# A change to a kernel

A Trainium2 kernel in raw Bass. Each change is traced through the code before it is run; then its result is given, and at the end why.

## The inputs

From the reference program:

~~~python
D_MODEL = 1024
BATCH = 1
SEQ = 1024
DEPTH = 1
PLE_DIM = 256
D_POOL = D_MODEL // 2
POOL_WINDOWS = (2, 4, 8, 16)
N_POOL_GROUPS = len(POOL_WINDOWS)
POOL_GROUP_DIM = D_POOL // N_POOL_GROUPS
SB_HEADS = 8
SB_HEAD_DIM = 64
D_SB = SB_HEADS * SB_HEAD_DIM
Q_BLOCK = 128
D_FF = ((8 * D_MODEL // 3 + 255) // 256) * 256
D_IN = D_POOL + 3 * D_SB + 2 * D_MODEL
RMS_EPS = 1e-6
A_HEADS = 8
A_HEAD_DIM = 64
A_WIDTH = A_HEADS * A_HEAD_DIM
DECAY_LORA = 64
ICLR_LORA = 64
DECAY_SCALE = 0.6065306597
GN_EPS = 64e-5
B_HEADS = 8
QK_NOPE_DIM = 64
QK_ROPE_DIM = 32
V_HEAD_DIM = 64
Q_LORA_RANK = 256
KV_LORA_RANK = 128
B_WIDTH = B_HEADS * V_HEAD_DIM
ROPE_THETA = 10000.0
NORM_EPS = 1e-6
N_BRANCHES = 2
SHIFT_COLS = 3 * A_WIDTH + DECAY_LORA + ICLR_LORA
IN_COLS = SHIFT_COLS + A_WIDTH + Q_LORA_RANK + KV_LORA_RANK + QK_ROPE_DIM + B_WIDTH + N_BRANCHES * D_MODEL
_drawn_inputs = setup_inputs
def setup_inputs(seed=0):
    out = dict(first_inputs(seed))
    for name, value in second_inputs(seed + 1).items():
        if name != "x":
            out[name + "_2"] = value
    return out
def setup_inputs(seed=0):
    import zlib
    import numpy as np
    out = dict(_drawn_inputs(seed))
    spreads = {}
    factors = {'pool_scale': 3.754,
     'norm_ple': 8.0,
     'b_gate_2': 8.0,
     'k_k_2': 48.2,
     'gn_bias_2': 57.728,
     'g_q_2': 8.0,
     'g_kv_2': 7.702,
     'w0_2': 3.371,
     'w_decay_up_2': 6.325,
     'w_iclr_up_2': 2.88,
     'k_a_2': 8.0,
     'gn_gain_2': 8.0}
    for name, (base, spread) in spreads.items():
        noise = np.random.default_rng([zlib.crc32(name.encode()), seed]).standard_normal(out[name].shape)
        drawn = base * np.exp(spread * noise) if base else spread * noise
        out[name] = __import__('jax').numpy.asarray(drawn.astype(out[name].dtype))
    for name, factor in factors.items():
        out[name] = (out[name] * factor).astype(out[name].dtype)
    return out
~~~

## The kernel

This version passes the check below. Parts that the changes do not touch are left out, as marked.

~~~python
from contextlib import ExitStack
import numpy as np
import concourse.bass as bass
from concourse import mybir
F32 = mybir.dt.float32
F32R = mybir.dt.float32r
I32 = mybir.dt.int32
ACT = mybir.ActivationFunctionType
ALU = mybir.AluOpType
AX = mybir.AxisListType
P = 128
D = 1024
S = 1024
HALF = 512
KT = D // P
SUB = 8
NEG = -2.0 ** 100
EPS = 1e-6
POOL_GROUPS = 4
WINDOWS = (2, 4, 8, 16)
PAIRS = 4
# ... lines 22 to 24 left out
FF_CHUNKS = (8, 8, 6)
# ... lines 26 to 37 left out
CONST = {}
# ... lines 39 to 44 left out
    CONST[_name] = (_at, _at + _width)
# ... lines 46 to 55 left out
BLK = {"pool": 0}
TILE = {"pool": 0}
def _stage(name, after, blocks, tiles):
    BLK[name] = BLK[after] + blocks
# ... lines 60 to 74 left out
    def sem(self, name):
        if name not in self.sems:
            self.sems[name] = self.ctx.enter_context(self.nc.semaphore(name))
        return self.sems[name]
    def at(self, name, offset, shape, dt=F32):
        return self.nc.alloc_sbuf_tensor_at(name, [P, *shape], dt, offset=offset)
def layout(nc, ctx):
    k = Core(nc, ctx)
    kb = 1024
    W = 16512
    K = W + 24 * kb
    H = K + 10 * kb
    X = H + 64 * kb
    C = X + 32 * kb
    V = C + 64 * kb
    k.w_raw = k.at("w_raw", W, [2, SUB, P])
    k.w_hi = k.at("w_hi", W + 8 * kb, [2, SUB, P], F32R)
    k.w_lo = k.at("w_lo", W + 16 * kb, [2, SUB, P], F32R)
    k.const = k.at("const", K, [N_CONST])
    k.vec = k.at("vec", V + 12 * kb, [N_VEC])
    k.one = k.at("one", V + 12 * kb + 4 * N_VEC, [1])
    k.h_hi = k.at("h_hi", H, [KT, S], F32R)
    k.h_lo = k.at("h_lo", H + 32 * kb, [KT, S], F32R)
    k.x = k.at("x_res", X, [KT, S])
    k.inv = k.at("inv", V, [S])
    k.tmp0 = k.at("tmp0", V + 4 * kb, [S])
    k.tmp1 = k.at("tmp1", V + 8 * kb, [S])
    k.tmp = [k.tmp0, k.tmp1]
    k.sq = [k.tmp0, k.tmp1]
    k.sq_ple = [k.at(f"sq_ple{n}", C + (16 + 4 * n) * kb, [S]) for n in range(2)]
    k.sq_next = [k.at(f"sq_next{n}", C + (44 + 4 * n) * kb, [S]) for n in range(2)]
    k.sumsq_next = k.at("sumsq_next", C + 40 * kb, [S])
    k.p_proj = k.at("p_proj", C + 24 * kb, [4, S])
    k.std_x1 = k.at("std_x1", C + 8 * kb, [S])
    k.std_again = k.at("std_again", C + 32 * kb, [S])
# ... lines 110 to 118 stand in the diff
    k.yb_lo = k.at("yb_lo", C + 48 * kb, [4, S], F32R)
    k.sb_q = [k.at(f"sb_q{h}", X + 4 * h * kb, [S]) for h in range(2)]
    k.sb_k = k.at("sb_k", X + 8 * kb, [S])
    k.sb_v = k.at("sb_v", X + 12 * kb, [KT, P])
    k.sb_a = k.at("sb_a", X + 16 * kb, [2 * S])
    k.sb_f = k.at("sb_f", X + 24 * kb, [2 * S])
    k.sb_vt = k.at("sb_vt", V + 4 * kb, [S])
    k.sb_o = k.at("sb_o", V + 4 * kb, [KT, P])
    k.sb_at = k.at("sb_at", V + 8 * kb, [2, HALF])
    k.merged = k.at("merged", X, [KT, S])
    k.x_again = k.at("x_again", C, [KT, S])
    k.hid_hi = k.at("hid_hi", C, [SUB, S], F32R)
    k.hid_lo = k.at("hid_lo", C + 32 * kb, [SUB, S], F32R)
    k.p_raw = k.at("p_raw", C + 16 * kb, [2, S])
    k.p_hi = k.at("p_hi", C, [2, S], F32R)
    k.p_lo = k.at("p_lo", C + 8 * kb, [2, S], F32R)
    k.cq_hi = k.at("cq_hi", X, [2, S], F32R)
    k.cq_lo = k.at("cq_lo", X + 8 * kb, [2, S], F32R)
    k.ckv_hi = k.at("ckv_hi", X + 16 * kb, [1, S], F32R)
    k.ckv_lo = k.at("ckv_lo", X + 20 * kb, [1, S], F32R)
    k.trig = k.at("trig", X + 24 * kb, [S])
    k.inv_q = k.at("inv_q", X + 28 * kb, [S])
# ... lines 141 to 161 left out
    k.ident_r = k.at("ident_r", free + 192, [P], F32R)
    k.sb_mask_r = k.at("sb_mask_r", free + 192 + 512, [P], F32R)
    k.mla_mask_r = k.at("mla_mask_r", K + 4 * N_CONST + 32 + 512, [P], F32R)
# ... lines 165 to 167 left out
    at = X + 3 * 4128
# ... lines 169 to 185 left out
    at = C + 12 * kb
# ... lines 187 to 195 left out
    k.back = [k.at(f"back{n}", at, [S]) for n, at in enumerate([X + 4 * n * kb for n in (0, 1, 2, 5, 6)] + [C, C + 4 * kb])]
    k.yb2_hi, k.yb2_lo, k.ya2_hi, k.ya2_lo = (k.at(name, H + 16 * n * kb, [PAIRS, S], F32R)
                                              for n, name in enumerate(("yb2_hi", "yb2_lo", "ya2_hi", "ya2_lo")))
    k.x1_again = k.at("x1_again", C, [KT, S])
    k.dps = nc.alloc_psum_tensor("dps", [P, 2, S], F32)
    k.aps = nc.alloc_psum_tensor("aps", [P, 4, HALF], F32)
    return k
def const(k, name, lo=0, hi=P):
    a, b = CONST[name]
    return k.const[lo:hi, a:b]
def vec(k, name, n):
    return k.vec[:, bass.ds(n + VEC[name], 1)] if not isinstance(n, int) else k.vec[:, VEC[name] + n:VEC[name] + n + 1]
# ... lines 208 to 215 stand in the diff
        if ready is not None:
            pe.wait_ge(k.sem(ready[0]), ready[1] + t + 1)
        for n, (w, x) in enumerate(((k.w_hi, rhs_hi), (k.w_hi, rhs_lo), (k.w_lo, rhs_hi))):
            for h in range(2):
                mm = k.nc.tensor.matmul(k.dps[0:rows, pair, h * HALF:(h + 1) * HALF], w[:, slot, sub + t, 0:rows],
                                        x(t)[:, h * HALF:(h + 1) * HALF],
                                        start=first and t == 0 and n == 0, stop=last and t == n_k - 1 and n == 2)
        if freed is not None and t < n_k - 1:
            mm.then_inc(k.sem(freed), 1)
    if done is not None:
# ... lines 226 to 232 stand in the diff
        w, x = ((k.w_hi, k.h_hi), (k.w_hi, k.h_lo), (k.w_lo, k.h_hi))[n % 6 // 2]
        mm = k.nc.tensor.matmul(k.dps[:, pair, h * HALF:(h + 1) * HALF], w[:, slot, t, :], x[:, t, h * HALF:(h + 1) * HALF],
                                start=n < 2, stop=n >= 6 * KT - 2, skip_group_check=True)
    if hi == 6 * KT:
        mm.then_inc(k.sem(done), 1)
def stat(k, pe, norm):
    pe.wait_ge(k.sem("sumsq_done"), KT * (norm + 1) + 2)
    for h in range(2):
        mm = k.nc.tensor.matmul(k.aps[:, h, :], const(k, "mean"), k.sumsq[:, h * HALF:(h + 1) * HALF],
                                start=True, stop=True)
    mm.then_inc(k.sem("stat_done"), 1)
def fixed_wait(k, act):
    act.wait_ge(k.sem("vec_loaded"), 16)
def gain_of(k, gain, n):
    return k.gain_next[:, n:n + 1] if gain == "next" else vec(k, gain, n)
def split_act(k, act, n, gain=None, src=None):
    src = k.x if src is None else src
    scale = 1.0 if gain is None else gain_of(k, gain, n)
    if not isinstance(n, int):
        fixed_wait(k, act)
    k.nc.scalar.activation(one(k.h_hi, n), one(src, n), ACT.Copy, scale=scale).then_inc(k.sem("h_hi_done"), 1)
def split_dve(k, dve, fill, n, gain=None, src=None):
    src = k.x if src is None else src
    dve.wait_ge(k.sem("h_hi_done"), n + (KT * fill + 1))
    if gain is None:
        ins = k.nc.vector.tensor_tensor(one(k.h_lo, n), one(src, n), one(k.h_hi, n).bitcast(F32), ALU.subtract)
    else:
        ins = k.nc.vector.scalar_tensor_tensor(one(k.h_lo, n), one(src, n), gain_of(k, gain, n),
                                               one(k.h_hi, n).bitcast(F32), ALU.mult, ALU.subtract)
    ins.then_inc(k.sem("h_lo_done"), 1)
def square_wait(k, act, norm, n):
    act.wait_ge(k.sem("sumsq_done"), n + (KT * norm + 1))
def square_act(k, act, norm, n, sq, waited=False):
# ... lines 266 to 269 left out
    k.nc.scalar.activation(sq, one(k.x, n), ACT.Square).then_inc(k.sem("sq_done"), 1)
def sumsq_begin(k, dve, norm):
    if norm:
        dve.wait_ge(k.sem("stat_done"), norm)
    k.nc.vector.memset(k.sumsq[:, :], 0.0).then_inc(k.sem("sumsq_zero"), 1)
    dve.wait_ge(k.sem("sumsq_zero"), norm + 1)
def sumsq_dve(k, dve, norm, n, sq):
    dve.wait_ge(k.sem("sumsq_done"), n + (KT * norm + 2))
    dve.wait_ge(k.sem("sq_done"), n + (KT * norm + 1))
    k.nc.vector.tensor_tensor(k.sumsq[:, :], k.sumsq[:, :], sq, ALU.add).then_inc(k.sem("sumsq_done"), 1)
def inv_act(k, act, norm):
    act.wait_ge(k.sem("stat_done"), norm + 1)
    k.nc.scalar.activation(k.std[:, :], k.aps[:, 0:2, :].rearrange("p a b -> p (a b)"), ACT.Sqrt,
                           bias=EPS).then_inc(k.sem("std_done"), 1)
def inv_dve(k, dve, norm):
    dve.wait_ge(k.sem("std_done"), norm + 1)
    k.nc.vector.reciprocal(k.inv[:, :], k.std[:, :]).then_inc(k.sem("inv_done"), 1)
# ... lines 287 to 356 stand in the diff
HALVES = [(0,), (1,), (2,), (3,), (0, 1), (2, 3), (0, 1), (2, 3)]
HALVES += [(0, 1), (2, 3), (0, 1), (2, 3), (0,), (1,), (2,), (3,)]
PREV = [max((v for v in range(u) if set(HALVES[v]) & set(HALVES[u])), default=None) for u in range(N_UNITS)]
TURNS = [(u, first, min(4, b + 1 - first)) for u, (h, b) in enumerate(UNITS) for first in range(0, b + 1, 4)]
N_TURNS = len(TURNS)
UNIT_END = [max(g for g, t in enumerate(TURNS) if t[0] == u) for u in range(N_UNITS)]
HEAD_END = [max(g for g, t in enumerate(TURNS) if UNITS[t[0]][0] == h) for h in range(2)]
def turned_after(s):
    upto = lambda s: s - (3 if s < N_UNITS and UNITS[s][1] < SMALL else 2) if s >= 0 else -1
    done = max([upto(r) for r in range(s)], default=-1)
    return range(max(done, -1) + 1, upto(s) + 1)
def sb_part(t, u):
    return t[:, HALVES[u][0] * HALF:HALVES[u][0] * HALF + (UNITS[u][1] + 1) * P]
def unit_turns(u):
    return [g for g, t in enumerate(TURNS) if t[0] == u]
# ... lines 372 to 377 left out
def sb_pe(k, pe):
    pe.wait_ge(k.sem("sb_pad_done"), 1)
    pe.wait_ge(k.sem("masks_done"), 3)
# ... lines 381 to 387 left out
        mm = k.nc.tensor.transpose(k.aps[:, b // 4, b % 4 * P:(b % 4 + 1) * P], k.sb_o[:, b, :], const(k, "ident"))
    mm.then_inc(k.sem("sb_ot_done"), 1)
def sb_pair_pe(k, pe, i, before):
    mul, ident = k.nc.tensor.matmul, const(k, "ident")
    blk, use = i * 4 + BLK["sb"], i * 2 + TILE["sb"] // 2
    branch = (lambda t: one(k.ya_hi, i), lambda t: one(k.ya_lo, i), 1)
    part = (rows(k.h_hi), rows(k.h_lo), KT)
# ... lines 395 to 399 left out
    if before is None:
# ... lines 401 to 404 left out
        pe.wait_ge(k.sem("pool_lo_done"), POOL_GROUPS)
# ... lines 406 to 413 left out
    def scores(u):
# ... lines 415 to 421 left out
        for lo in range(0, (b + 1) * P, HALF):
            hi = min(lo + HALF, (b + 1) * P)
# ... lines 424 to 427 left out
    def turn(g):
        u, first, n = TURNS[g]
# ... lines 430 to 435 left out
    def values(g):
        u, first, n = TURNS[g]
# ... lines 438 to 469 left out
def sb_result_dve(k, dve, i):
    dve.wait_ge(k.sem("sb_yb_hi_done"), i + 1)
    k.nc.vector.tensor_tensor(one(k.yb_lo, i), k.aps[:, 0:2, :].rearrange("p a b -> p (a b)"), one(k.yb_hi, i).bitcast(F32),
                              ALU.subtract).then_inc(k.sem("sb_y_done"), 1)
def sb_pair_dve(k, dve, i, before):
    v = k.nc.vector
    blk = i * 4 + BLK["sb"]
    n_v, n_q, n_k = (1, 2, 3) if before is None else (2, 3, 4)
    def branch():
        dve.wait_ge(k.sem("sb_ya_hi_done"), i + 1)
        v.scalar_tensor_tensor(one(k.ya_lo, i), k.dps[:, 1, :], vec(k, "pool_scale", i), one(k.ya_hi, i).bitcast(F32),
                               ALU.mult, ALU.subtract).then_inc(k.sem("pair1_out"), 1)
    if before is not None:
        branch()
# ... lines 484 to 489 stand in the diff
    ins.then_inc(k.sem("pair1_out"), 1)
    dve.wait_ge(k.sem("blk_done"), blk + n_k)
    for t, done in ((slice(0, HALF), "sb_k_done"), (slice(HALF, S), "pair0_out")):
        v.tensor_tensor(k.sb_k[:, t], k.dps[:, 0, t], k.inv[:, t], ALU.mult).then_inc(k.sem(done), 1)
    if before is None:
        branch()
    for u in range(N_UNITS):
        fail, a, w = sb_part(k.sb_f, u), sb_part(k.sb_a, u), (UNITS[u][1] + 1) * P
        n = i * N_UNITS + (u + 1)
        back = fail[:, ::-1]
        dve.wait_ge(k.sem("sb_f_done"), n)
        v.tensor_tensor_scan(back, back, k.zero[:, 0:1].to_broadcast([P, w]), 1.0, ALU.mult, ALU.add).then_inc(k.sem("sb_scan_done"), 1)
# ... lines 502 to 509 left out
def sb_result_act(k, act, i):
    act.wait_ge(k.sem("sb_ot_done"), i + 1)
    fixed_wait(k, act)
    k.nc.scalar.activation(one(k.yb_hi, i), k.aps[:, 0:2, :].rearrange("p a b -> p (a b)"), ACT.Copy).then_inc(k.sem("sb_yb_hi_done"), 1)
def sb_pair_act(k, act, i, before):
    a = k.nc.scalar
    def copy(g):
        u, first, n = TURNS[g]
# ... lines 518 to 520 left out
        a.activation(k.sb_at[:, g % 2, 0:n * P], sb_turned(k, g)[:, 0:n * P], ACT.Copy).then_inc(k.sem("sb_at_done"), 1)
    def take(h):
        act.wait_ge(k.sem("sb_pv_done"), i * N_TURNS + (HEAD_END[h] + 1))
        a.activation(k.sb_o[:, :, h * HD:(h + 1) * HD], sb_sums(k, h).rearrange("p (a b) -> p a b", a=KT), ACT.Copy).then_inc(k.sem("sb_o_done"), 1)
    def branch(n):
        act.wait_ge(k.sem("blk_done"), i * 4 + (BLK["sb"] + n))
        fixed_wait(k, act)
        a.activation(one(k.ya_hi, i), k.dps[:, 1, :], ACT.Copy, scale=vec(k, "pool_scale", i)).then_inc(k.sem("sb_ya_hi_done"), 1)
# ... lines 529 to 532 left out
    a.activation(k.sb_v[:, :, :].rearrange("p a b -> p (a b)"), k.aps[:, 2:4, :].rearrange("p a b -> p (a b)"),
                 ACT.Copy).then_inc(k.sem("sb_v_done"), 1)
# ... lines 535 to 560 left out
def merge_pe(k, pe, blk0, use0, ready=None):
    def gates(i, j):
        blk, use = i * 6 + (blk0 + 3 * j), [i * 4 + (use0[g] + 2 * j) for g in range(2)]
# ... lines 564 to 566 left out
        blk, use = i * 6 + (blk0 + 3 * j), [i * 4 + (use0[g] + 2 * j) for g in range(2)]
# ... lines 568 to 571 left out
    else:
        pe.wait_ge(k.sem(ready[0]), ready[1])
# ... lines 574 to 580 left out
def merge_dve(k, dve, blk0, use0):
    v = k.nc.vector
    def gates(i, j):
        blk = i * 6 + (blk0 + 3 * j)
        for g in range(2):
            dve.wait_ge(k.sem("blk_done"), blk + (g + 1))
            v.tensor_tensor(k.tmp[g][:, :], k.dps[:, g, :], k.inv[:, :], ALU.mult).then_inc(k.sem(f"pair{g}_out"), 1)
    def branches(i, j):
        n, blk, use = i * 2 + j, i * 6 + (blk0 + 3 * j), [i * 4 + (use0[g] + 2 * j) for g in range(2)]
# ... lines 590 to 592 left out
        dve.wait_ge(k.sem("blk_done"), blk + 3)
# ... lines 594 to 597 left out
        v.tensor_tensor(one(k.merged, n), one(k.merged, n), k.tmp1[:, :], ALU.add).then_inc(k.sem("merged_done"), 1)
# ... lines 599 to 607 left out
        split_dve(k, dve, 1, n, src=k.merged)
    branches(KT // 2 - 1, 1)
    split_dve(k, dve, 1, KT - 1, src=k.merged)
def merge_act(k, act, use0, bias):
    with act.Fori(0, KT // 2) as i:
        for j in range(2):
            for g in range(2):
                act.wait_ge(k.sem(f"pair{g}_out"), i * 4 + (use0[g] + 2 * j + 2))
# ... lines 616 to 620 left out
    act.wait_ge(k.sem("blk_done"), blk_end)
    for n in range(KT):
        act.wait_ge(k.sem("merged_done"), KT * call + n + 1)
        split_act(k, act, n, src=k.merged)
# ... lines 625 to 627 left out
        split_dve(k, dve, fill, n, src=k.merged)
def out_pe(k, pe):
    def tile(i, j, freed=None):
        dense(k, pe, i * 2 + (BLK["out"] + j), j, 0, rows(k.h_hi), rows(k.h_lo), KT, j, i + TILE["out"] // 2, "blk_done",
              ready=("h_lo_done", KT) if j == 0 else None, freed=freed)
# ... lines 633 to 637 left out
def out_dve(k, dve):
# ... lines 639 to 641 left out
    def add(i, j):
        n = i * 2 + j
        dve.wait_ge(k.sem("blk_done"), i * 2 + (BLK["out"] + j + 1))
        v.tensor_tensor(one(k.x, n), k.dps[:, j, :], one(k.x_again, n), ALU.add).then_inc(k.sem(f"pair{j}_out"), 1)
# ... lines 646 to 657 left out
def out_act(k, act, x_t):
    merged_split_act(k, act, BLK["out"] - 1, 0)
    act.wait_ge(k.sem("blk_done"), BLK["out"])
    act.dma_start(k.x_again[:, :, :], x_t).then_inc(k.sem("x_again_loaded"), 16)
    def square(i, j):
        act.wait_ge(k.sem(f"pair{j}_out"), i + (TILE["out"] // 2 + 2))
# ... lines 664 to 671 left out
    act.wait_ge(k.sem("blk_done"), BLK["ffn"])
# ... lines 673 to 677 left out
    before, blk, tile = 0, BLK["ffn"], TILE["ffn"]
    for c, n in enumerate(FF_CHUNKS):
        yield c, n, before, blk, tile, blk + 2 * n, tile + 2 * n
        before, blk, tile = before + n, blk + 2 * n + KT, tile + 2 * n + KT
def ffn_pe(k, pe):
    for c, n_f, before, blk, tile, blk_d, tile_d in ffn_places():
        def gate(i, ready=None):
            dense(k, pe, i * 2 + blk, 0, 0, rows(k.h_hi), rows(k.h_lo), KT, 0, i + tile // 2, "blk_done", ready=ready)
        def up(i):
            dense(k, pe, i * 2 + (blk + 1), 1, 0, rows(k.h_hi), rows(k.h_lo), KT, 1, i + tile // 2, "blk_done")
# ... lines 688 to 694 left out
        with pe.Fori(0, KT // 2) as i:
            for j in range(2):
                dense(k, pe, i * 2 + (blk_d + j), j, 0, rows(k.hid_hi), rows(k.hid_lo), n_f, j, i + tile_d // 2, "blk_done",
                      ready=("hid_lo_done", before) if j == 0 else None)
def ffn_dve(k, dve):
    v = k.nc.vector
    for c, n_f, before, blk, tile, blk_d, tile_d in ffn_places():
        with dve.Fori(0, n_f) as i:
            dve.wait_ge(k.sem("blk_done"), i * 2 + (blk + 1))
            v.tensor_tensor(k.tmp0[:, :], k.dps[:, 0, :], k.inv[:, :], ALU.mult).then_inc(k.sem("pair0_out"), 1)
            dve.wait_ge(k.sem("blk_done"), i * 2 + (blk + 2))
            v.tensor_tensor(k.tmp1[:, :], k.dps[:, 1, :], k.inv[:, :], ALU.mult).then_inc(k.sem("pair1_out"), 1)
# ... lines 707 to 710 left out
            v.tensor_tensor(one(k.hid_lo, i), k.tmp1[:, :], one(k.hid_hi, i).bitcast(F32), ALU.subtract).then_inc(k.sem("hid_lo_done"), 1)
            dve.wait_ge(k.sem("hid_lo_done"), i + (before + 1))
        last = c == len(FF_CHUNKS) - 1
        if last:
            sumsq_begin(k, dve, 2)
        with dve.Fori(0, KT // 2) as i:
            for j in range(2):
                n = i * 2 + j
                dve.wait_ge(k.sem("blk_done"), i * 2 + (blk_d + j + 1))
                v.tensor_tensor(one(k.x, n), k.dps[:, j, :], one(k.x, n), ALU.add).then_inc(k.sem(f"pair{j}_out"), 1)
# ... lines 721 to 723 left out
def ffn_act(k, act):
    a = k.nc.scalar
    for c, n_f, before, blk, tile, blk_d, tile_d in ffn_places():
        with act.Fori(0, n_f) as i:
# ... lines 728 to 731 left out
            a.activation(one(k.hid_hi, i), k.tmp1[:, :], ACT.Copy).then_inc(k.sem("hid_hi_done"), 1)
        if c == len(FF_CHUNKS) - 1:
            with act.Fori(0, KT // 2) as i:
                for j in range(2):
                    act.wait_ge(k.sem(f"pair{j}_out"), i + (tile_d // 2 + 2))
                    square_wait(k, act, 2, i * 2 + j)
                    split_act(k, act, i * 2 + j, "norm_ple")
                    square_act(k, act, 2, i * 2 + j, k.sq[j][:, :], waited=True)
GATE_AT = (0, 2, 3, 4, 5, 7, 8, 9)
PROJ_AT = (1, 6)
def ple_pe(k, pe):
    b, use = BLK["ple"], TILE["ple"] // 2
    for n in range(KT):
        dense(k, pe, b + GATE_AT[n], GATE_AT[n] % 2, 0, rows(k.h_hi), rows(k.h_lo), KT, 0, use + n, "blk_done",
              ready=("h_lo_done", 3 * KT) if n == 0 else None, freed="ple_h_free" if n == KT - 1 else None)
# ... lines 747 to 753 left out
def ple_dve(k, dve):
# ... lines 755 to 758 left out
    for t in range(2):
        dve.wait_ge(k.sem("p_hi_done"), t + 1)
        v.tensor_tensor(k.p_lo[:, t, :], k.p_raw[:, t, :], k.p_hi[:, t, :].bitcast(F32), ALU.subtract).then_inc(k.sem("p_lo_done"), 1)
# ... lines 762 to 764 left out
    def gate(n):
        dve.wait_ge(k.sem("blk_done"), b + GATE_AT[n] + 1)
        v.tensor_tensor(k.tmp[n % 2][:, :], k.dps[:, 0, :], k.inv[:, :], ALU.mult).then_inc(k.sem("pair0_out"), 1)
# ... lines 768 to 771 left out
        v.tensor_tensor(k.x[:, n, :], k.x[:, n, :], k.tmp[n % 2][:, :], ALU.add).then_inc(k.sem("ple_x_done"), 1)
    def sums(n):
# ... lines 774 to 776 left out
        v.tensor_tensor(k.sumsq_next[:, :], k.sumsq_next[:, :], k.sq_next[n % 2][:, :], ALU.add).then_inc(k.sem("sumsq_next_done"), 1)
# ... lines 778 to 785 left out
def ple_act(k, act, p_t, x1_t, pos_t):
    a = k.nc.scalar
    b, use = BLK["ple"], TILE["ple"] // 2
    act.wait_ge(k.sem("blk_done"), b)
    act.dma_start(k.p_raw[:, :, :], p_t).then_inc(k.sem("p_loaded"), 16)
    act.wait_ge(k.sem("p_loaded"), 16)
    for t in range(2):
        a.activation(k.p_hi[:, t, :], k.p_raw[:, t, :], ACT.Copy).then_inc(k.sem("p_hi_done"), 1)
    inv_act(k, act, 2)
    def keep(n):
# ... lines 796 to 798 left out
            act.wait_ge(k.sem("blk_done"), b + PROJ_AT[n // 4] + 1)
        if n >= 4:
            act.wait_ge(k.sem("ple_x_done"), n - 3)
        a.activation(k.p_proj[:, n % 4, :], k.dps[:, 1, :], ACT.Copy).then_inc(k.sem("pair1_out"), 1)
# ... lines 803 to 826 left out
    act.wait_ge(k.sem("blk_done"), BLK["mla"])
# ... lines 828 to 873 left out
def latent_dve(k, dve):
# ... lines 875 to 893 left out
    dve.wait_ge(k.sem("blk_done"), BLK["mla"] + 1)
# ... lines 895 to 897 left out
        dve.wait_ge(k.sem("blk_done"), BLK["mla"] + n + 2)
        v.tensor_tensor(k.latent[:, (n + 2) % 3, :], k.dps[:, pair, :], k.inv[:, :], ALU.mult).then_inc(k.sem(f"pair{pair}_out"), 1)
    def low(n, out, gain, at):
        dve.wait_ge(k.sem("latent_hi_done"), n)
        hi, lo = (k.ckv_hi, k.ckv_lo) if gain == "g_kv" else (k.cq_hi, k.cq_lo)
# ... lines 903 to 945 left out
GROUPS = [(b, g, min(4, b + 1 - g)) for b in range(KT) for g in range(0, b + 1, 4)]
# ... lines 947 to 960 left out
    dve.wait_ge(k.sem("blk_done"), mla_block(i))
# ... lines 962 to 968 left out
def mla_pair_pe(k, pe, i, end):
    mul, ident = k.nc.tensor.matmul, const(k, "ident")
    for h in range(2):
        def scores(b):
# ... lines 973 to 976 left out
            for lo in range(0, (b + 1) * P, HALF):
                hi = min(lo + HALF, (b + 1) * P)
# ... lines 979 to 983 left out
        def turn(g):
            b, first, n = GROUPS[g]
# ... lines 986 to 992 left out
        def values(g):
            b, first, n = GROUPS[g]
# ... lines 995 to 1008 left out
            mm = k.nc.tensor.transpose(k.dps[:, 1, b * HD:(b + 1) * HD], k.mla_vt[HD:P, b * P:(b + 1) * P], const(k, "ident", HD, P)[:, HD:P])
# ... lines 1010 to 1051 left out
        dve.wait_ge(k.sem("blk_done"), mla_block(i) + 1)
# ... lines 1053 to 1111 left out
        self.sem, self.names = sem, names
# ... lines 1113 to 1122 left out
Y_COPIES = Steps("rw_y_copy", ["y", "sq", "std"])
# ... lines 1124 to 1129 left out
GATE_PAIR = (1, 1, 0, 1)
# ... lines 1131 to 1140 left out
    def at(self, steps, name):
        n = len(steps.names)
        return self.i * (2 * n) + (self.g * n + steps.names.index(name) + 1)
# ... lines 1144 to 1172 left out
def rw_pair_pe(k, pe, i, before):
    mul = k.nc.tensor.matmul
    blk, use0, use1 = rw_block(i), i * RW_USES + (RW_USE0 + 1), i * RW_USES + RW_USE1
# ... lines 1176 to 1188 left out
    first, last = Half(k, i, 0), Half(k, i, 1)
# ... lines 1190 to 1193 left out
def rw_half_pe(k, pe, u, before, tiles):
# ... lines 1195 to 1198 left out
    def fill(n):
        nonlocal filled
        for at in range(filled, min(filled + n, 6 * KT * len(tiles))):
            lo = at % (6 * KT)
            dense_part(k, pe, *tiles[at // (6 * KT)], "blk_done", lo, lo + 1)
# ... lines 1204 to 1210 left out
    def turned(name, lhs):
        ident = const(k, "pair_ident")
# ... lines 1213 to 1279 left out
        at = slice(c % 2 * HD, (c % 2 + 1) * HD)
# ... lines 1281 to 1297 left out
def rw_result_pe(k, pe, u, name):
    src, wait = {"mean": (flat(k.half["y"]), (Y_COPIES, "y")), "var": (k.rw_out[:, u.g, :], (Y_COPIES, "sq"))}[name]
    u.wait(pe, *wait)
    k.nc.tensor.matmul(k.aps[:, 3, :], const(k, "headsum"), src, start=True, stop=True).then_inc(k.sem("rw_y_product"), 1)
def rw_dve(k, dve):
    v = k.nc.vector
    dve.wait_ge(k.sem("yb_spilled"), 16)
    for n in range(3):
        zeroed = v.memset(k.rw_pad[n][:, 0:1], 0.0)
    zeroed.then_inc(k.sem("rw_zeroed"), 1)
    dve.wait_ge(k.sem("rw_zeroed"), 1)
    dve.wait_ge(k.sem("blk_done"), BLK["rwkv"] + 2)
# ... lines 1310 to 1316 left out
    for step in Y_VALUES.names + ["gated"]:
# ... lines 1318 to 1327 left out
def rw_pair_dve(k, dve, i, before):
    v = k.nc.vector
    blk, use = rw_block(i), (i * RW_USES + (RW_USE0 + 1), i * RW_USES + RW_USE1)
    def take(n, seq, pair, nth):
        dve.wait_ge(k.sem("blk_done"), blk + (n + 1))
        v.tensor_tensor(seq, k.dps[:, pair, :], k.inv[:, :], ALU.mult).then_inc(k.sem(f"pair{pair}_out"), 1)
        dve.wait_ge(k.sem(f"pair{pair}_out"), use[pair] + (nth + 2))
# ... lines 1335 to 1344 left out
    for h in range(2):
        t = slice(h * HALF, (h + 1) * HALF)
        v.tensor_tensor_scan(k.rw_l[:, t], const(k, "reset"), k.rw_sg[:, t], 0.0, ALU.mult, ALU.add).then_inc(k.sem("rw_l_done"), 1)
    dve.wait_ge(k.sem("rw_l_done"), i * 2 + 2)
    v.tensor_tensor(k.rw_sg[:, :], k.rw_l[:, :], k.rw_sg[:, :], ALU.subtract).then_inc(k.sem("rw_lp_done"), 1)
    dve.wait_ge(k.sem("rw_kk_root_done"), i + 1)
    dve.wait_ge(k.sem("pair1_out"), use[1] + 3)
    v.tensor_scalar(k.rw_e[:, :], k.rw_b[:, :], -1.0, vec(k, "k_a", i), ALU.add, ALU.mult).then_inc(k.sem("rw_rate_done"), 1)
# ... lines 1353 to 1356 left out
    for n, step in enumerate(steps):
        step().then_inc(k.sem("rw_unit_done"), 1)
        dve.wait_ge(k.sem("rw_unit_done"), i * 4 + (n + 1))
    dve.wait_ge(k.sem("rw_rate_done"), i + 1)
    v.scalar_tensor_tensor(k.rw_k, k.rw_e[:, :], 1.0, k.rw_k, ALU.add, ALU.mult).then_inc(k.sem("rw_in_done"), 1)
    dve.wait_ge(k.sem("rw_in_done"), i + 1)
    dve.wait_ge(k.sem("rw_s_zero"), i + 1)
    first, last = Half(k, i, 0), Half(k, i, 1)
# ... lines 1365 to 1374 left out
def rw_ahead_dve(k, dve, u, steps):
# ... lines 1376 to 1380 left out
    mul = lambda name, x, y: v.tensor_tensor(out[name], x, y, ALU.mult)
# ... lines 1382 to 1405 left out
def rw_half_dve(k, dve, u, before):
# ... lines 1407 to 1411 left out
    def result_step():
        if before is not None:
            step = next(rest, None)
# ... lines 1415 to 1425 left out
    for first, which, out, part in (("lt", "lev0_t", "xt", "xt_part"), ("l", "lev0", "xm", "x_part")):
        u.wait(dve, PRODUCTS, first)
        mask(out, first, which).then_inc(made, 1)
        u.wait(dve, VALUES, part)
        v.tensor_tensor(m[out][:, :, :], masked(k, "pair_ident"), m[out][:, :, :], ALU.subtract).then_inc(made, 1)
# ... lines 1431 to 1434 left out
    for l in LEVEL_STEPS:
# ... lines 1436 to 1438 left out
        for n, out in (("x", "xm"), ("xt", "xt")):
            if (n, l) != ("x", LEVELS):
                u.wait(dve, PRODUCTS, f"{n}{l}")
                v.tensor_tensor(m[out][:, :, :], m[out][:, :, :], taken(f"{n}{l}"), ALU.subtract).then_inc(made, 1)
# ... lines 1443 to 1445 left out
def rw_chunks_dve(k, dve, u):
# ... lines 1447 to 1452 left out
    for c in range(NC):
        at = slice(c % 2 * HD, (c % 2 + 1) * HD)
        u.wait(dve, PRODUCTS, f"w1s{c}")
        v.scalar_tensor_tensor(m["u"][:, c, :], k.aps[:, 0, at], -1.0, m["u0"][:, c, :], ALU.mult, ALU.subtract).then_inc(made, 1)
# ... lines 1457 to 1461 left out
        v.scalar_tensor_tensor(out, m["s"][:, c, :], pc, k.aps[:, 1, at], ALU.mult, ALU.add).then_inc(made, 1)
def rw_result_dve(k, dve, u, step):
# ... lines 1464 to 1466 left out
    if step == "centred":
        u.wait(dve, Y_PRODUCTS, "mean")
        v.scalar_tensor_tensor(y[:, :], k.aps[:, 3, :], -1.0 / HD, flat(k.half["y"]), ALU.mult, ALU.add).then_inc(made, 1)
    elif step.startswith("rstd"):
        part = slice(int(step[-1]) * P, (int(step[-1]) + 1) * P)
        u.wait(dve, Y_COPIES, "std")
        v.reciprocal(k.rw_rstd[:, part], k.rw_rstd[:, part]).then_inc(made, 1)
# ... lines 1474 to 1476 left out
    elif step == "gained":
        u.wait(dve, Y_VALUES, "normed")
        v.tensor_scalar(y[:, :], y[:, :], vec(k, "gn_gain", u.i), vec(k, "gn_bias", u.i), ALU.mult, ALU.add).then_inc(made, 1)
    elif step == "summed":
        u.wait(dve, Y_VALUES, "gained")
        v.tensor_tensor(y[:, :], y[:, :], flat(k.ahead["rkv"][u.g]), ALU.add).then_inc(made, 1)
# ... lines 1483 to 1487 left out
def rw_act(k, act, w_up, branches, gates):
# ... lines 1489 to 1497 left out
    last = Half(k, PAIRS - 1, 1)
    for step in ("sq", "std"):
        rw_result_act(k, act, last, step)
    act.wait_ge(k.sem("rw_gated"), 2 * PAIRS)
    a.activation(k.ya2_hi[:, PAIRS - 1, :], k.rw_out[:, :, :].rearrange("p a b -> p (a b)"), ACT.Copy).then_inc(k.sem("branch_hi_done"), 1)
    gate_load(k, act, 0, 1, gates)
def rw_pair_act(k, act, i, before, w_up, branches, gates):
# ... lines 1505 to 1522 left out
    first, last = Half(k, i, 0), Half(k, i, 1)
# ... lines 1524 to 1530 left out
def rw_exps_act(k, act, u):
    a = k.nc.scalar
    for n, (src, sign) in enumerate(((k.rw_l, -1), (k.rw_sg, -1), (k.rw_l, 1))):
        a.activation(k.rw_t[n][:, :], src[:, u.tokens], ACT.Exp, scale=sign * DECAY).then_inc(k.sem("rw_exps"), 1)
# ... lines 1535 to 1537 left out
def rw_gate_act(k, act, u, n, gates):
    pair = GATE_PAIR[n]
    act.wait_ge(k.sem("blk_done"), rw_block(u.i) + (GATE_BLOCK[n] + 1))
# ... lines 1541 to 1546 left out
    k.nc.scalar.activation(k.gate_out[:, :], k.dps[:, pair, :], ACT.Copy).then_inc(k.sem(f"pair{pair}_out"), 1)
    act.wait_ge(k.sem(f"pair{pair}_out"), u.i * RW_USES + ((RW_USE0 + 1, RW_USE1)[pair] + GATE_USE[n] + 2))
# ... lines 1549 to 1551 left out
def rw_half_act(k, act, u, before, after, branches, gates):
# ... lines 1553 to 1555 left out
    def copy(name):
        u.wait(act, PRODUCTS, name)
        a.activation(flat(m[name]), bank(k, name), ACT.Copy).then_inc(k.sem("rw_copy"), 1)
# ... lines 1559 to 1588 left out
def rw_result_act(k, act, u, step):
    a = k.nc.scalar
    done = k.sem("rw_y_copy")
    if step == "y":
        u.wait(act, Y_PRODUCTS, "y")
        a.activation(flat(k.half["y"]), k.aps[:, 3, :], ACT.Copy).then_inc(done, 1)
# ... lines 1595 to 1604 left out
def back_tile(k, n):
    hi, lo = (k.yb2_hi, k.yb2_lo) if n < PAIRS else (k.ya2_hi, k.ya2_lo)
# ... lines 1607 to 1616 left out
def back_act(k, act):
    act.wait_ge(k.sem("blk_done"), BLK["merge2"])
    for n in range(BACK):
        act.wait_ge(k.sem(f"branch_loaded{n}"), 16)
        k.nc.scalar.activation(back_tile(k, n)[0], k.back[n][:, :], ACT.Copy).then_inc(k.sem("branch_hi_done"), 1)
def back_pool(k, pool):
    for n in range(BACK):
        hi, lo = back_tile(k, n)
        pool.wait_ge(k.sem("branch_hi_done"), n + 1)
        k.nc.gpsimd.tensor_tensor(lo, k.back[n][:, :], hi.bitcast(F32), ALU.subtract).then_inc(k.sem("branch_lo_done"), 1)
# ... lines 1627 to 1644 left out
def merge2_dve(k, dve):
    v = k.nc.vector
    def scale(n, g):
        dve.wait_ge(k.sem(f"gate{g}_loaded"), n * 16 + 16)
        v.tensor_tensor(k.tmp[g][:, :], k.tmp[g][:, :], k.inv[:, :], ALU.mult).then_inc(k.sem(f"gate{g}_scaled"), 1)
    for g in range(2):
        scale(0, g)
    def tile(n):
# ... lines 1653 to 1655 left out
        dve.wait_ge(k.sem("blk_done"), n + (BLK["merge2"] + 1))
# ... lines 1657 to 1659 left out
        v.tensor_tensor(one(k.merged, n), one(k.merged, n), k.tmp1[:, :], ALU.add).then_inc(k.sem("merged_done"), 1)
# ... lines 1661 to 1680 left out
def out2_pe(k, pe):
    with pe.Fori(0, KT // 2) as i:
        for j in range(2):
            dense(k, pe, i * 2 + (BLK["out2"] + j), j, 0, rows(k.h_hi), rows(k.h_lo), KT, j, i + OUT2_USE[j], "blk_done",
                  ready=("h_lo_done", 5 * KT) if j == 0 else None)
    stat(k, pe, 4)
def out2_act(k, act, x1_t, std_t):
    act.wait_ge(k.sem("blk_done"), BLK["out2"])
# ... lines 1689 to 1691 left out
    with act.Fori(0, KT // 2) as i:
        for j in range(2):
            act.wait_ge(k.sem(f"pair{j}_out"), i + (OUT2_USE[j] + 2))
            square_act(k, act, 4, i * 2 + j, k.sq[j][:, :])
    inv_act(k, act, 4)
def out2_dve(k, dve):
# ... lines 1698 to 1702 left out
    for n in range(KT):
        j = n % 2
        dve.wait_ge(k.sem("blk_done"), BLK["out2"] + n + 1)
        v.tensor_copy(k.x[:, n, :], k.dps[:, j, :]).then_inc(k.sem(f"pair{j}_out"), 1)
        sumsq_dve(k, dve, 4, n, k.sq[j][:, :])
# ... lines 1708 to 1716 left out
    inv_dve(k, dve, 4)
    for n in range(KT):
        v.scalar_tensor_tensor(k.x[:, n, :], k.x[:, n, :], vec(k, "g_post", n), k.inv[:, :], ALU.mult,
                               ALU.mult).then_inc(k.sem("post_done"), 1)
        dve.wait_ge(k.sem("x1_again_done"), n + 1)
        dve.wait_ge(k.sem("post_done"), n + 1)
        v.tensor_tensor(k.x1_again[:, n, :], k.x1_again[:, n, :], k.x[:, n, :], ALU.add).then_inc(k.sem("result_done"), 1)
def store_sync(k, sp, out):
    for n in range(KT):
        sp.wait_ge(k.sem("result_done"), n + 1)
        sp.dma_start(out[:, n, :], k.x1_again[:, n, :]).then_inc(k.sem("stored"), 16)
    sp.wait_ge(k.sem("stored"), KT * 16)
# ... lines 1729 to 1738 stand in the diff
    g.memset(k.one[:, :], 1.0).then_inc(k.sem("one_done"), 1)
    pool.wait_ge(k.sem("one_done"), 1)
    ones = k.one[:, 0:1].to_broadcast([P, SUB * P]).rearrange("p (a b) -> p a b", a=SUB)
    def split(i, s, first):
        pool.wait_ge(k.sem(f"w_loaded{s}"), i * 16 + 16)
# ... lines 1744 to 1753 stand in the diff
            split(i, s, False)
    back_pool(k, pool)
    with pool.Fori(stop, n_blk // 2) as i:
        for s in range(2):
            split(i, s, False)
def program(nc, ctx, t, n_blk, out):
    k = layout(nc, ctx)
    block = ctx.enter_context(nc.Block())
    @block.sync
    def _(sp):
        sp.dma_start(k.vec[:, :], t["vec"]).then_inc(k.sem("vec_loaded"), 16)
        stream_sync(k, sp, t["w_stream"], n_blk, t["const"])
        store_sync(k, sp, out)
# ... lines 1767 to 1770 left out
    def _(pe):
        pool_pe(k, pe)
        sb_pe(k, pe)
        merge_pe(k, pe, BLK["merge"], (TILE["merge"] // 2,) * 2)
# ... lines 1775 to 1854 left out
        b, at = np.zeros((P, SUB, P), np.float32), 0
# ... lines 1856 to 1867 left out
        for part in (*projections, branch) if g == 0 else (branch, *projections):
# ... lines 1869 to 1930 left out
    arrays = {"x_t": np.ascontiguousarray(tiles(i["x"][0].T)), "p_t": np.ascontiguousarray(tiles(i["p"][0, 0].T)),
              "w_stream": stream(i), "vec": vectors(i), "const": constants(),
              "pos_t": np.ascontiguousarray(np.broadcast_to(i["positions_2"].astype(np.int32, copy=False), (P, S))),
              "w_up": np.ascontiguousarray(np.concatenate([i["w_decay_up_2"], i["w_iclr_up_2"]]).reshape(P, PAIRS, P).transpose(1, 0, 2))}
# ... lines 1935 to 1945 left out
~~~

## The check

Each version is built for the chip and then run in the instruction-level simulator with its race detector on. The run must end, and the outputs must be finite and agree with the reference within bounds. A version can fail by a data race, a semaphore race, a deadlock, NaN or inf, wrong values, a read of memory that it has not written, or a refusal by the build. The simulator fills memory that was never written with NaN and refuses most reads of bytes that still belong to an earlier tile.

## Change 1, to the kernel above

~~~diff
--- before.py
+++ after.py
@@ -110,9 +110,9 @@
     k.inv_again = k.at("inv_again", C + 36 * kb, [S])
     k.sumsq = k.at("sumsq", C + 56 * kb, [S])
     k.std = k.at("std", C + 60 * kb, [S])
-    k.u_pad = k.at("u_pad", X, [16 + S])
-    k.win = [k.at(f"win{n}", X + (n + 1) * 4160, [16 + S]) for n in range(2)]
-    k.pooled = k.at("pooled", X + 3 * 4160, [S])
+    k.u_pad = [k.at(f"u_pad{g}", C + 32 * kb + 4160 * g, [16 + S]) for g in range(POOL_GROUPS)]
+    k.win = [k.at(f"win{n}", X + 19 * kb + n * 4160, [16 + S]) for n in range(2)]
+    k.pooled = k.at("pooled", X + 28 * kb, [S])
     k.ya_hi = k.at("ya_hi", C, [4, S], F32R)
     k.ya_lo = k.at("ya_lo", C + 16 * kb, [4, S], F32R)
     k.yb_hi = k.at("yb_hi", C + 32 * kb, [4, S], F32R)
@@ -208,8 +208,8 @@
 def one(t, n):
     return t[:, n, :] if isinstance(n, int) else t[:, bass.ds(n, 1), :].rearrange("p a t -> p (a t)")
 def dense(k, pe, blk, slot, sub, rhs_hi, rhs_lo, n_k, pair, use, done, rows=P, ready=None,
-          first=True, last=True, freed=None):
-    pe.wait_ge(k.sem("w_split"), blk + 1)
+          first=True, last=True, split=2, freed=None):
+    pe.wait_ge(k.sem("w_split"), blk + split)
     if first:
         pe.wait_ge(k.sem(f"pair{pair}_out"), use + 1)
     for t in range(n_k):
@@ -226,7 +226,7 @@
         mm.then_inc(k.sem(done), 1)
 def dense_part(k, pe, blk, slot, pair, use, done, lo, hi):
     if lo == 0:
-        pe.wait_ge(k.sem("w_split"), blk + 1)
+        pe.wait_ge(k.sem("w_split"), blk + 2)
         pe.wait_ge(k.sem(f"pair{pair}_out"), use + 1)
     for n in range(lo, hi):
         t, h = n // 6, n % 2
@@ -287,70 +287,88 @@
     dve.wait_ge(k.sem("inv_done"), norm + 1)
 def rows(x):
     return lambda t: x[:, t, :]
+X_PARTS = ((0, 1), (1, 2), (2, 5), (5, 8))
 def entry_act(k, act, x_t):
-    for q in range(4):
-        act.dma_start(k.x[:, 2 * q:2 * q + 2, :], x_t[:, 2 * q:2 * q + 2, :]).then_inc(k.sem(f"x_loaded{q}"), 16)
+    for q, (lo, hi) in enumerate(X_PARTS):
+        act.dma_start(k.x[:, lo:hi, :], x_t[:, lo:hi, :]).then_inc(k.sem(f"x_loaded{q}"), 16)
     act.wait_ge(k.sem("vec_loaded"), 16)
+    for q, (lo, hi) in enumerate(X_PARTS):
+        act.wait_ge(k.sem(f"x_loaded{q}"), 16)
+        for n in range(lo, hi):
+            split_act(k, act, n, "norm_mix")
     for n in range(KT):
-        if n % 2 == 0:
-            act.wait_ge(k.sem(f"x_loaded{n // 2}"), 16)
-        split_act(k, act, n, "norm_mix")
         square_act(k, act, 0, n, k.sq[n % 2][:, :])
+def raw_act(k, act, g):
+    act.wait_ge(k.sem("blk_done"), BLK["pool"] + g + 1)
+    act.wait_ge(k.sem("u_zero"), 1)
+    k.nc.scalar.activation(k.u_pad[g][:, 16:], k.dps[:, g % 2, :], ACT.Copy).then_inc(k.sem(f"pair{g % 2}_out"), 1)
+def entry_dve(k, dve):
+    for g in range(POOL_GROUPS):
+        zeroed = k.nc.vector.memset(k.u_pad[g][:, 0:16], 0.0)
+    zeroed.then_inc(k.sem("u_zero"), 1)
+    dve.wait_ge(k.sem("vec_loaded"), 16)
+    for n in range(KT):
+        split_dve(k, dve, 0, n, "norm_mix")
+    sumsq_begin(k, dve, 0)
+    for n in range(KT):
+        sumsq_dve(k, dve, 0, n, k.sq[n % 2][:, :])
+    inv_dve(k, dve, 0)
+def pool_pe(k, pe):
+    later = lambda x: lambda t: x[:, t + 4, :]
+    dense(k, pe, BLK["pool"], 0, 0, rows(k.h_hi), rows(k.h_lo), 4, 0, 0, None, ready=("h_lo_done", 0), last=False, split=1)
+    dense(k, pe, BLK["pool"], 0, 4, later(k.h_hi), later(k.h_lo), 4, 0, 0, "blk_done", ready=("h_lo_done", 4), first=False)
+    for g in range(1, POOL_GROUPS):
+        dense(k, pe, BLK["pool"] + g, g % 2, 0, rows(k.h_hi), rows(k.h_lo), KT, g % 2, g // 2, "blk_done")
+        if g == 1:
+            pe.wait_ge(k.sem("const_loaded"), 16)
+            stat(k, pe, 0)
+def pool_dve(k, dve):
+    for g in range(POOL_GROUPS - 1):
+        pool_group_dve(k, dve, g)
+def pool_group_dve(k, dve, g):
+    v = k.nc.vector
+    w, u_pad, sums = WINDOWS[g], k.u_pad[g], sum(range(g + 1)) + g + 1
+    dve.wait_ge(k.sem("const_loaded"), 16)
+    dve.wait_ge(k.sem(f"pair{g % 2}_out"), g // 2 + 2)
+    v.tensor_tensor(u_pad[:, 16:], u_pad[:, 16:], k.inv[:, :], ALU.mult).then_inc(k.sem("win_done"), 1)
+    dve.wait_ge(k.sem("win_done"), sums)
+    src, reach, step = u_pad, 1, 1
+    while step < w:
+        dst = k.win[0] if src is not k.win[0] else k.win[1]
+        v.tensor_tensor(dst[:, reach:], src[:, reach:], src[:, reach - step:16 + S - step],
+                        ALU.add).then_inc(k.sem("win_done"), 1)
+        sums += 1
+        dve.wait_ge(k.sem("win_done"), sums)
+        src, step = dst, 2 * step
+        reach += step
+    if g:
+        dve.wait_ge(k.sem("pool_hi_done"), g)
+    a = CONST["pool_count"][0] + 16 * g
+    v.tensor_tensor(k.pooled[:, 0:16], src[:, 16:32], k.const[:, a:a + 16], ALU.mult).then_inc(k.sem("head_done"), 1)
+    v.scalar_tensor_tensor(k.pooled[:, 16:], src[:, 32:], 1.0 / w, u_pad[:, 32:], ALU.mult,
+                           ALU.subtract).then_inc(k.sem("body_done"), 1)
+    dve.wait_ge(k.sem("head_done"), g + 1)
+    v.tensor_tensor(k.pooled[:, 0:16], k.pooled[:, 0:16], u_pad[:, 16:32], ALU.subtract).then_inc(k.sem("pooled_done"), 1)
+    dve.wait_ge(k.sem("pool_hi_done"), g + 1)
+    v.tensor_tensor(k.ya_lo[:, g, :], k.pooled[:, :], k.ya_hi[:, g, :].bitcast(F32),
+                    ALU.subtract).then_inc(k.sem("pool_lo_done"), 1)
+def pool_act(k, act):
+    raw_act(k, act, 0)
+    raw_act(k, act, 1)
     inv_act(k, act, 0)
     act.wait_ge(k.sem("const_loaded"), 16)
     for out, name in ((k.ident_r, "ident"), (k.sb_mask_r, "sb_mask"), (k.mla_mask_r, "mla_mask")):
         k.nc.scalar.activation(out[:, :], const(k, name), ACT.Copy).then_inc(k.sem("masks_done"), 1)
-def entry_dve(k, dve):
-    dve.wait_ge(k.sem("vec_loaded"), 16)
-    sumsq_begin(k, dve, 0)
-    for n in range(KT):
-        split_dve(k, dve, 0, n, "norm_mix")
-        sumsq_dve(k, dve, 0, n, k.sq[n % 2][:, :])
-    inv_dve(k, dve, 0)
-def pool_pe(k, pe):
-    for g in range(POOL_GROUPS):
-        dense(k, pe, BLK["pool"] + g, g % 2, 0, rows(k.h_hi), rows(k.h_lo), KT, g % 2, g // 2, "blk_done",
-              ready=("h_lo_done", 0) if g == 0 else None)
+    raw_act(k, act, 2)
+    for g in range(POOL_GROUPS - 1):
+        pool_group_act(k, act, g)
         if g == 0:
-            pe.wait_ge(k.sem("const_loaded"), 16)
-            stat(k, pe, 0)
-def pool_dve(k, dve):
-    v = k.nc.vector
-    dve.wait_ge(k.sem("const_loaded"), 16)
-    v.memset(k.u_pad[:, 0:16], 0.0).then_inc(k.sem("u_zero"), 1)
-    sums = 0
-    for g, w in enumerate(WINDOWS):
-        dve.wait_ge(k.sem("blk_done"), BLK["pool"] + g + 1)
-        if g == 0:
-            dve.wait_ge(k.sem("inv_done"), 1)
-            dve.wait_ge(k.sem("u_zero"), 1)
-        v.tensor_tensor(k.u_pad[:, 16:], k.dps[:, g % 2, :], k.inv[:, :], ALU.mult).then_inc(k.sem(f"pair{g % 2}_out"), 1)
-        dve.wait_ge(k.sem(f"pair{g % 2}_out"), g // 2 + 2)
-        src, reach, step = k.u_pad, 1, 1
-        while step < w:
-            dst = k.win[0] if src is not k.win[0] else k.win[1]
-            v.tensor_tensor(dst[:, reach:], src[:, reach:], src[:, reach - step:16 + S - step],
-                            ALU.add).then_inc(k.sem("win_done"), 1)
-            sums += 1
-            dve.wait_ge(k.sem("win_done"), sums)
-            src, step = dst, 2 * step
-            reach += step
-        if g:
-            dve.wait_ge(k.sem("pool_hi_done"), g)
-        a = CONST["pool_count"][0] + 16 * g
-        v.tensor_tensor(k.pooled[:, 0:16], src[:, 16:32], k.const[:, a:a + 16], ALU.mult).then_inc(k.sem("head_done"), 1)
-        v.scalar_tensor_tensor(k.pooled[:, 16:], src[:, 32:], 1.0 / w, k.u_pad[:, 32:], ALU.mult,
-                               ALU.subtract).then_inc(k.sem("body_done"), 1)
-        dve.wait_ge(k.sem("head_done"), g + 1)
-        v.tensor_tensor(k.pooled[:, 0:16], k.pooled[:, 0:16], k.u_pad[:, 16:32], ALU.subtract).then_inc(k.sem("pooled_done"), 1)
-        dve.wait_ge(k.sem("pool_hi_done"), g + 1)
-        v.tensor_tensor(k.ya_lo[:, g, :], k.pooled[:, :], k.ya_hi[:, g, :].bitcast(F32),
-                        ALU.subtract).then_inc(k.sem("pool_lo_done"), 1)
-def pool_act(k, act):
-    for g in range(POOL_GROUPS):
-        act.wait_ge(k.sem("body_done"), g + 1)
-        act.wait_ge(k.sem("pooled_done"), g + 1)
-        k.nc.scalar.activation(k.ya_hi[:, g, :], k.pooled[:, :], ACT.Copy).then_inc(k.sem("pool_hi_done"), 1)
+            raw_act(k, act, 3)
+    pool_group_act(k, act, POOL_GROUPS - 1)
+def pool_group_act(k, act, g):
+    act.wait_ge(k.sem("body_done"), g + 1)
+    act.wait_ge(k.sem("pooled_done"), g + 1)
+    k.nc.scalar.activation(k.ya_hi[:, g, :], k.pooled[:, :], ACT.Copy).then_inc(k.sem("pool_hi_done"), 1)
 UNITS = [(0, b) for b in range(KT)] + [(1, b) for b in range(KT - 1, -1, -1)]
 N_UNITS = len(UNITS)
 SMALL = HALF // P
@@ -484,6 +502,8 @@
         sb_result_dve(k, dve, before)
     dve.wait_ge(k.sem("blk_done"), blk + n_v)
     v.tensor_tensor(k.sb_vt[:, :], k.dps[:, 0, :], k.inv[:, :], ALU.mult).then_inc(k.sem("pair0_out"), 1)
+    if before is None:
+        pool_group_dve(k, dve, POOL_GROUPS - 1)
     dve.wait_ge(k.sem("blk_done"), blk + n_q)
     for h, head in enumerate(HEADS):
         ins = v.scalar_tensor_tensor(k.sb_q[h][head, :], k.dps[head, 1, :], HD ** -0.5, k.inv[head, :], ALU.mult, ALU.mult)
@@ -1729,10 +1749,11 @@
 def stream_sync(k, sp, w_stream, n_blk, consts):
     for s in range(2):
         sp.dma_start(k.w_raw[:, s], w_stream[s]).then_inc(k.sem(f"w_loaded{s}"), 16)
+    sp.wait_ge(k.sem("x_loaded3"), 16)
     sp.dma_start(k.const[:, :], consts).then_inc(k.sem("const_loaded"), 16)
     with sp.Fori(1, n_blk // 2) as i:
         for s in range(2):
-            sp.wait_ge(k.sem("w_split"), i * 2 + (s - 1))
+            sp.wait_ge(k.sem("w_split"), i * 2 + s)
             sp.dma_start(k.w_raw[:, s], w_stream[bass.ds(i * 2 + s, 1)].rearrange("a p k n -> p (a k) n")).then_inc(k.sem(f"w_loaded{s}"), 16)
 def stream_pool(k, pool, n_blk):
     g = k.nc.gpsimd
@@ -1744,10 +1765,15 @@
         if not first:
             pool.wait_ge(k.sem("blk_done"), i * 2 + (s - 1))
         g.tensor_tensor(k.w_hi[:, s], k.w_raw[:, s], ones, ALU.mult).then_inc(k.sem("w_hi_done"), 1)
-        pool.wait_ge(k.sem("w_hi_done"), i * 2 + (s + 1))
+        pool.wait_ge(k.sem("w_hi_done"), i * 2 + (s + 2))
         g.tensor_tensor(k.w_lo[:, s], k.w_raw[:, s], k.w_hi[:, s].bitcast(F32), ALU.subtract).then_inc(k.sem("w_split"), 1)
-    for s in range(2):
-        split(0, s, True)
+    pool.wait_ge(k.sem("w_loaded0"), 16)
+    for n in range(2):
+        part = slice(4 * n, 4 * n + 4)
+        g.tensor_tensor(k.w_hi[:, 0, part], k.w_raw[:, 0, part], ones[:, part], ALU.mult).then_inc(k.sem("w_hi_done"), 1)
+        pool.wait_ge(k.sem("w_hi_done"), n + 1)
+        g.tensor_tensor(k.w_lo[:, 0, part], k.w_raw[:, 0, part], k.w_hi[:, 0, part].bitcast(F32), ALU.subtract).then_inc(k.sem("w_split"), 1)
+    split(0, 1, True)
     stop = BLK["merge2"] // 2 + 1
     with pool.Fori(1, stop) as i:
         for s in range(2):
~~~

### Trace

1. The diff in order.
 - Layout: `u_pad` becomes four tiles at `C + 32 * kb + 4160 * g`; `win` and `pooled` move to X+19 KiB and X+28 KiB.
 - `dense` and `dense_part`: the `w_split` wait becomes `blk + 2`, and `dense` gains a `split` argument.
 - Entry: `X_PARTS` DMA splits; all `h` splits run first, then the squares; DVE is reordered likewise, and the four `u_pad` memsets come first.
 - `raw_act` is new: ACT evacuates `dps` into `u_pad[g]` and increments `pair{g%2}_out`.
 - `pool_pe`: block 0 runs in two halves, and `stat` moves after block 1.
 - `pool_dve` handles groups 0 to 2; group 3 moves into `sb_pair_dve` after `sb_vt`.
 - `stream_sync`: the const load waits for `x_loaded3`, and reloads wait for `i * 2 + s`.
 - `stream_pool`: block 0 is split in two parts, and the `w_hi_done` wait rises by one.

2. Space and aliases. One tile is (16+1024)·4 = 4160 bytes. `u_pad` spans C+32768 to C+49408. That covers `yb_hi` (C+32 to 48 KiB) and the first 256 bytes of `yb_lo`, but not `sumsq` (C+56 KiB), `std` (C+60 KiB), or `ya_hi`/`ya_lo` (C to C+32 KiB). `win` spans X+19456 to X+27776 and `pooled` X+28672 to X+32768, so they are disjoint. Both sit over `x` tiles 4 to 7, and later over `sb_a`/`sb_f`.

3. Can DVE write `win[0]` while ACT still reads `x`? Squares are the last ACT reads of `x`. Each `sumsq_dve` waits for `sq_done` of n+1, reaching 8 for n=7, and it precedes `inv_dve` and group 0 on DVE. DVE's own `split_dve` reads come earlier still. Closed.

4. `w_split` counts. Pool increments to 1 after block 0 subtiles 0-3, to 2 after subtiles 4-7, and to 3 after block 1; block b ends at b+2. The first half waits `split=1`, so 1, and reads `w[:, 0, 0..3]`. The second waits 2 and reads `sub + t` = 4..7. Block 1 waits 3. Reload of block 2 (i=1, s=0) waits 2: block 0 is wholly split. Block 3 waits 3: block 1 is split. A middle case, i=10, s=1 (block 21), waits 21, the count after block 19. All agree.

5. `w_hi_done` counts. Parts give 1 and 2, each awaited by `n + 1`. `split(0, 1, True)` makes 3 and waits 0+1+2 = 3. For i=1, s=0 the write makes 4 and the wait is 4. The overwrite of `w_hi` still waits `blk_done` ≥ b−1, the completion of block b−2. `ones[:, part]` is a [128,4,128] broadcast matching both operands. Closed.

6. Does the split accumulation keep one group? First call: `start` is true only at t=0, n=0, for both halves h; `last=False` gives no stop. Second call: `first=False`, so no start, and stop falls at t=3, n=2. Nothing else writes pair 0 in between. With `done` None the increment is skipped, and the second call raises `blk_done`. The h_lo waits are 1..4, then 5..8, and `later` reads x[:, t+4]. Sound.

7. Reordered entry. `split_act` has no dependence on DVE; `split_dve` n waits `h_hi_done` n+1. The squares then alternate two buffers under the `sumsq_done` protocol; `square_wait`, at n+1, and `sumsq_dve`, at n+2, keep their values. `stat` waits for 10, which is all eight sums. ACT's loop over parts covers 0, 1, 2..4, 5..7: eight tiles. SP waits on `x_loaded3` only after issuing `vec` and both weight loads, and ACT issues the x DMAs before any wait. No cycle.

8. Pair semaphores. The dense wait `use + 1` shows a base of 1. Block 0 waits pair0 ≥ 1; `raw_act(0)` makes 2; block 2 (use 1) waits 2; `raw_act(2)` makes 3. Pair 1: `raw_act(1)` makes 2, block 3 waits 2, `raw_act(3)` makes 3. Group waits `g // 2 + 2` are 2, 2, 3, 3. `sb_vt` next takes pair0 to 4, after `blk_done` of the v block, whose dense waits for the pair 0 evacuation. Group 3 waits on pair1, where DVE's q increment comes later in program order. No increment can stand in for another.

9. Are the zero heads visible? Four DVE memsets, with the increment on the fourth only; the Trainium skill's PSUM page calls the VectorE queue strict FIFO, and engine-attached updates fire on completion. `raw_act` waits `u_zero` ≥ 1, and DVE reads the heads only after `pair*_out` from that same ACT copy. A transitive chain therefore covers the reads. ACT writes columns 16 onward, disjoint from the memset.

10. `win_done` counts. Group g issues one scale and g+1 adds. Formula starts: g=0 gives 1, g=1 gives 1+2 = 3 (after 2 earlier), g=2 gives 3+3 = 6 (after 5), g=3 gives 6+4 = 10 (after 9). Each add is awaited. The largest window has reach 1, 3, 7, 15, within the 16 pad columns. `win` reuse across groups follows the `pool_hi_done` wait of the preceding group, which needed `body_done`.

11. Deadlock question: group 3 on DVE sits after the v block, while ACT's `pool_group_act(3)` waits for it. ACT order: raw 0, raw 1, inv, masks, raw 2, group 0, raw 3, groups 1 to 3. PE's v needs pair0 = 3, q needs pair1 = 3; both come before ACT's group 3 wait. `inv_act` needs `stat_done`, which PE issues after block 1, needing initial buffers, `const_loaded` and the sums. DVE group 0 needs raw 0 and `inv`. `masks_done` precedes the blocking point.

12. PE waits `pool_lo_done` ≥ 4 before the branch product. Weight order for the first pair is `(*projections, branch)`, and `n_v, n_q, n_k = 1, 2, 3`. The printed wait follows four left-out lines under `if before is None`; the branch is fourth, so a wait there fits projections issued first. Those lines, and the writer of `sb_pad_done`, are not printed. No printed line forms a cycle.

13. Later reuse. `sb_a`, `sb_f` over `win`/`pooled`: scores need q and k, which DVE issues after group 3. `sb_v` at X+12 to 16 KiB misses `win`. `yb_hi` over `u_pad[0]`, and `yb_lo` over `u_pad[3]`'s tail, are written only at the pair result, after `pooled_done` of group 3. ACT reading PSUM into SBUF fp32 is legal.

14. Forecast. The counts agree, and each moved read has a writer ordered before it. The riskiest new access is group 3's use of `u_pad[3]`, `win` and `pooled` inside the first pair; `dve.wait_ge(k.sem(f"pair{g % 2}_out"), g // 2 + 2)` and `pool_lo_done` close it. The remaining doubt lies in the unprinted order around the PE's `pool_lo_done` wait. A pass is expected.

Verdict before the run: it passes the check (chance of passing: 84 in 100).

### Result

The version passed the check. It also gave the right result on a Trainium2 chip.

## Why change 1 passed

A near version deadlocked:

~~~text
DeadlockException: Deadlock detected!
simulate(): machine quiescent with 7 timeline(s) still parked — deadlock:
  The program has branches, so an instruction said to be still to come may never run.
  Core 0: PE is stuck at I-541 (EventSemaphore, just before kernel.py:220): masks_done (Sem119) is 0 and must be >= 3. Nothing found on this core adds to it.
  Core 0: DVE is stuck at I-12003 (TensorTensor, kernel.py:501): blk_done (Sem110) is 4 and must be >= 5. PE I-589 (Matmult, kernel.py:220) would add 1, but comes 48 instructions after I-541, where PE is stuck; 87 more instructions would add to it.
[cut]
~~~

From that version to this one:

~~~diff
--- before.py
+++ after.py
@@ -357,4 +357,7 @@
     raw_act(k, act, 1)
     inv_act(k, act, 0)
+    act.wait_ge(k.sem("const_loaded"), 16)
+    for out, name in ((k.ident_r, "ident"), (k.sb_mask_r, "sb_mask"), (k.mla_mask_r, "mla_mask")):
+        k.nc.scalar.activation(out[:, :], const(k, name), ACT.Copy).then_inc(k.sem("masks_done"), 1)
     raw_act(k, act, 2)
     for g in range(POOL_GROUPS - 1):
~~~

The change moves the pooling tail: group 3 now runs on DVE inside the first pair, and `pool_act` is rebuilt around `raw_act`. The place where this could most easily have broken is a producer lost while blocks were moved. `sb_pe` has `pe.wait_ge(k.sem("masks_done"), 3)` as its second wait, after the one on `sb_pad_done`, and the printed code raises `masks_done` only in the loop over `k.ident_r`, `k.sb_mask_r` and `k.mla_mask_r`. That loop stood at the end of `entry_act`; in the diff its lines are unchanged context that now belongs to the new `pool_act`, still after `inv_act(k, act, 0)`: three copies, three increments, behind `act.wait_ge(k.sem("const_loaded"), 16)`. SP issues the const load once `x_loaded3` arrives, which depends on no PE work, so the wait is met.

The near version lacks just that wait and loop. Its message follows: PE is stuck with "masks_done (Sem119) is 0 and must be >= 3. Nothing found on this core adds to it." DVE then waits for `blk_done` 5 while it stands at 4, since the matmul that would add 1 lies 48 instructions behind the stuck PE wait. Four pool blocks had finished. The rule, from the code and the message, is that a wait needs an increment that can reach it.

The trace in hindsight. The forecast was right. Steps 8 and 11 decide it: pair counts meet their waits, and step 11 says "`masks_done` precedes the blocking point". That closes the real risk, though without counting the three increments against the wait for 3. Step 14 names group 3's buffers as the riskiest access; the near run shows the mask loop as one point whose loss deadlocks. Step 10's recount holds: scale counts end at 1, 3, 6, 10. Step 12 rested on left-out lines around `pool_lo_done` and on the unseen writer of `sb_pad_done`; the pass settles that neither blocks the run.

To carry over. When a change moves or rebuilds an engine's block, list each semaphore the removed lines increment and find, for every remaining wait on it, enough increments that can run before that wait blocks their producer.
